# A change to a kernel

A Trainium2 kernel in raw Bass. Each change is traced through the code before it is run; then its result is given, and at the end why.

## The inputs

From the reference program:

~~~python
D_MODEL = 1024
BATCH = 1
SEQ = 256
DEPTH = 2
N_A = DEPTH // 2
N_B = DEPTH - N_A
CONV_WIDTH = 31
FFN_CONV_WIDTH = 3
D_FF = 2816
N_HEADS = 8
HEAD_DIM = D_MODEL // N_HEADS
WINDOWS = (128, 512, 2048)
DILATIONS = (1, 4, 16)
N_GROUPS = len(WINDOWS)
Q_WIDTH = N_GROUPS * N_HEADS * HEAD_DIM
BLOCK = 128
EPS = 1e-6
NEG_INF = -1e30
DEPTH_2 = 1
GRID_W = 64
CTX_LEN = 256
NH_M = 4
DQK_M = D_MODEL // 8
DV_M = D_MODEL // 4
MLSTM_CHUNK = 128
NH_D = 8
DH_D = D_MODEL // 16
Q_BLOCK = 128
ROPE_BASE = 10000.0
N_EXPERTS = 32
TOP_K = 4
D_FF_2 = D_MODEL
SWIGLU_LIMIT = 7.0
SWIGLU_ALPHA = 1.702
EXPERT_BLOCK = 128
NORM_EPS = 1e-6
SPLIT_SIZES = (NH_M * DQK_M, NH_M * DQK_M, NH_M * DV_M, 4 * NH_M, NH_M * DV_M,
               NH_D * 2 * DH_D, NH_D * 2 * DH_D, NH_D * 2 * DH_D, D_MODEL, D_MODEL)
IN_COLS = sum(SPLIT_SIZES)
_drawn_inputs = setup_inputs
def setup_inputs(seed=0):
    out = dict(first_inputs(seed))
    for name, value in second_inputs(seed + 1).items():
        if name != "x":
            out[name + "_2"] = value
    return out
def setup_inputs(seed=0):
    import zlib
    import numpy as np
    out = dict(_drawn_inputs(seed))
    spreads = {}
    factors = {'ffn_post_g': 3.363,
     'cm_b_in': 4.267,
     'cm_ln_b': 4.022,
     'kv_norm_g': 3.891,
     'ffn_dw_b': 4.194,
     'ctx_2': 2.962,
     'ada_b_2': 4.351,
     'norm1_g_2': 8.0,
     'norm2_g_2': 8.0,
     'mlstm_gate_b_2': 2.883,
     'mlstm_norm_g_2': 121.211,
     'diff_lambda_2': 8.0,
     'diff_norm_g_2': 40.819,
     'router_b_2': 36.247,
     'exp_b1_2': 38.282,
     'exp_b2_2': 200.0,
     'final_norm_g_2': 26.968}
    for name, (base, spread) in spreads.items():
        noise = np.random.default_rng([zlib.crc32(name.encode()), seed]).standard_normal(out[name].shape)
        drawn = base * np.exp(spread * noise) if base else spread * noise
        out[name] = jnp.asarray(drawn.astype(out[name].dtype))
    for name, factor in factors.items():
        out[name] = (out[name] * factor).astype(out[name].dtype)
    return out
~~~

## The kernel

This version passes the check below. Parts that the changes do not touch are left out, as marked.

~~~python
from contextlib import ExitStack
import numpy as np
import concourse.bass as bass
from concourse import mybir
P = 128
T = 256
D = 1024
KT = D // P
D_FF = 2816
FT = D_FF // P
TAPS = 31
GROUPS = 3
# ... lines 13 to 25 left out
UNIT_BANKS = 3
STAT = 3
# ... lines 28 to 49 left out
FIRST_UNIT, SLABS_OF, UNITS_OF = {}, {}, {}
# ... lines 51 to 53 left out
    FIRST_UNIT[_n], SLABS_OF[_n], UNITS_OF[_n] = _u, _k, _w
# ... lines 55 to 130 left out
class Steps:
    def __init__(self, eng, sem):
        self.eng, self.sem, self.n, self.base = eng, sem, 0, 0
    def do(self, ins):
        self.n += 1
        ins.then_inc(self.sem, 1)
        return self.n
    def ended(self, upto=None):
        self.eng.wait_ge(self.sem, self.base + (self.n if upto is None else upto))
# ... lines 140 to 142 left out
def build(nc, d_x, d_ctx, d_par, d_con, d_mmask, d_rows, d_gatew, d_routerw, d_b1, d_b2, d_cond, d_dense, d_experts, d_out):
    ctx = ExitStack()
    with ctx:
# ... lines 146 to 148 left out
        for kind, count, stages in (
                ("sq", KT, norms + ["hm", "do", "n10", "n11"]), ("sum", 1, norms + ["n10", "n11"]),
                ("root", 1, norms + ["n10", "n11"]), ("x", KT, ["n1", "n3", "n6", "n8"]),
                ("h", KT, ["n0", "n2", "n4", "n5", "n7", "n11"]), ("h", KT, ["ln", "nc", "n9", "n10"]),
                ("p", KT, ["nc", "n9"]), ("tap", 2 * FT, ["ffn0", "ffn1"]), ("silu", FT, ["ffn0", "ffn1"]),
                ("act", FT, ["ffn0", "ffn1"]), ("cv", 2 * FT, ["ffn0", "ffn1"]), ("presum", KT - 1, ["n0", "n2", "n4", "n7", "nc", "n10"]),
# ... lines 155 to 158 left out
        def before(name):
            return shared.get(name, (name, 0))[1]
        def sem(name):
            name = shared.get(name, (name, 0))[0]
            if name not in sems:
                sems[name] = ctx.enter_context(nc.semaphore(name))
            return sems[name]
# ... lines 166 to 169 left out
        X = sb("X", KT * T)[:, :].rearrange("p (c t) -> p c t", c=KT)
# ... lines 171 to 176 left out
        banks = [ctx.enter_context(nc.psum_tensor(f"bank{i}", [P, 512], F32)) for i in range(8)]
        def C(name, n=128, at=0):
            return con[:, CON[name] + at:CON[name] + at + n]
        def par_col(name, i):
            return par[:, PAR[name] + i:PAR[name] + i + 1]
# ... lines 182 to 184 left out
        def tiles(ap, c):
            return ap.rearrange("p (c t) -> p c t", c=c)
        ident, ones = C("ident"), C("ones")
        H = tiles(area(0, 2048), KT)
        SQ = tiles(area(2048, 2048), KT)
        RS = area(4096, 512)
        TMP = area(4608, 1024)
        NB = 5632
# ... lines 193 to 198 left out
        Y = tiles(area(NB + 4864, 2048), KT)
# ... lines 200 to 257 left out
        SR = [area(MO + 64 + 64 * i, 64) for i in range(9)]
# ... lines 259 to 265 left out
        MOD = tiles(small[:, 0:96], 48)
        EPS_COL = small[:, 120:121]
        EPS_D = small[:, 96:97]
        EPS_M = small[:, 97:98]
        RCOL = small[:, 98:100]
# ... lines 271 to 290 left out
        def unit_ready(eng, u):
            eng.wait_ge(sem(f"unit{u % UNIT_BANKS}"), u // UNIT_BANKS + 1)
        def unit_half(eng, u, halves):
            eng.wait_ge(sem(f"read{u % UNIT_BANKS}"), 2 * (u // UNIT_BANKS) + halves)
        def read_sem(u):
            return sem(f"read{u % UNIT_BANKS}")
# ... lines 297 to 371 left out
        def _(sp):
            sp.dma_start(X, d_x).then_inc(sem("x_in"), 16)
# ... lines 374 to 443 left out
            for c in range(0, KT, 2):
                sp.wait_ge(sem("n11_h"), before("n11_h") + c + 2)
                sp.dma_start(d_out[:, c:c + 2, :], H[:, c:c + 2, :]).then_inc(sem("out_done"), 16)
            sp.wait_ge(sem("out_done"), 64)
        @block.tensor
        def _(pe):
            def keep_busy(u, count):
                for _ in range(count):
                    nc.tensor.matmul(half_of(u, 1), ident, C("ident", T), start=True, stop=True)
            def product(u, g, src, token_major=False, wait_chunk=None, busy=0):
# ... lines 454 to 457 left out
                if wait_chunk:
                    keep_busy(u, busy)
                    for k in range(KT):
                        wait_chunk(k)
                        for j in range(2):
                            ins = nc.tensor.matmul(half_of(u, j), w[:, k, j * P:(j + 1) * P], src[:, k, :],
                                                   start=(k == 0 and j == 0), stop=(k == KT - 1), skip_group_check=True)
                    ins.then_inc(sem(f"unit{u % UNIT_BANKS}"), 1)
# ... lines 466 to 475 left out
                ins.then_inc(sem(f"unit{u % UNIT_BANKS}"), 1)
            def stage(name, src, ready=None, token_major=False, first=0, count=None, busy=0):
                n = SLABS_OF[name] if count is None else count
                for i in range(first, first + n):
                    wait = (lambda k: pe.wait_ge(sem(ready), before(ready) + k + 1)) if ready and i == first else None
                    product(FIRST_UNIT[name] + i, SLAB_AT[name, i], src, token_major, wait, busy)
            def half_product(o, g, j):
                w = slab(g).rearrange("p (k n) -> p k n", k=KT)
                for k in range(KT):
                    ins = nc.tensor.matmul(o, w[:, k, j * P:(j + 1) * P], H[:, k, :], start=(k == 0), stop=(k == KT - 1))
                return ins
            def gate_half(n):
                name, i, j = ("go", "ga")[n // 8], n % 8 // 2, n % 2
                u, g = FIRST_UNIT[name] + i, SLAB_AT[name, i]
                if j == 0:
                    slab_loaded(pe, g)
                    unit_half(pe, u - UNIT_BANKS, 2)
                ins = half_product(half_of(u, j), g, j)
                if j:
                    ins.then_inc(sem(f"unit{u % UNIT_BANKS}"), 1)
            def gb_half(n):
# ... lines 497 to 500 left out
                half_product(banks[STAT][:, (n % 2) * T:(n % 2 + 1) * T], g, n % 2).then_inc(sem("gb_done"), 1)
            def stat(name, half, mat, sq=SQ, first=0, end=KT):
                for c in range(first, end):
                    pe.wait_ge(sem(name + "_sq"), before(name + "_sq") + c + 1)
                    ins = nc.tensor.matmul(banks[STAT][:, half * T:(half + 1) * T], mat, sq[:, c, :],
                                           start=(c == 0), stop=(c == KT - 1))
                if end == KT:
                    ins.then_inc(sem(name + "_sum"), 1)
            def presummed(name, half=1):
# ... lines 510 to 515 stand in the diff
                        pe.wait_ge(sem(name + "_sq"), before(name + "_sq") + c + 1)
                    else:
                        pe.wait_ge(sem(name + "_part"), before(name + "_part") + KT - 3)
                    ins = nc.tensor.matmul(banks[STAT][:, 0:T], mean, SQ[:, c, :], start=(n == 0), stop=(n == 2))
                ins.then_inc(sem(name + "_sum"), 1)
            def ffn_out(layer, stat_name):
                name = f"ffn{layer}_out"
                split = SLABS_OF[name] - 2
                for i in range(split):
# ... lines 525 to 527 left out
                    for kk in range(2):
                        k = 2 * i + kk
                        pe.wait_ge(sem(f"ffn{layer}_act"), before(f"ffn{layer}_act") + k + 1)
                        for m in range(KT):
                            ins = nc.tensor.matmul(
                                banks[WORK + m // 2][:, (m % 2) * T:(m % 2 + 1) * T],
                                w[:, kk, m * P:(m + 1) * P], F_ACT[:, k, :],
                                start=(k == 0 and m % 2 == 0), stop=False, skip_group_check=True)
# ... lines 536 to 539 left out
                for m in range(KT):
                    for k in range(2 * split, FT):
                        w = slab(SLAB_AT[name, k // 2]).rearrange("p (k n) -> p k n", k=2)
                        ins = nc.tensor.matmul(acc(m), w[:, k % 2, m * P:(m + 1) * P], F_ACT[:, k, :],
                                               start=False, stop=(k == FT - 1), skip_group_check=True)
# ... lines 545 to 548 left out
                part_summed(stat_name)
            def attention():
                def scores(h):
                    if h:
                        pe.wait_ge(sem("att_masked"), 4 * h)
                    else:
                        for i in range(GROUPS):
                            unit_half(pe, FIRST_UNIT["q"] + i, 2)
# ... lines 557 to 570 left out
                for h in range(HEADS):
# ... lines 572 to 598 left out
                    for g in range(GROUPS):
                        for kt in range(2):
                            v = V_T[:, kt, (g * HEADS + h) * P:(g * HEADS + h + 1) * P]
                            ins = nc.tensor.matmul(o[:, P:T], v, A_PT[:, (2 * g + kt) * P:(2 * g + kt + 1) * P],
                                                   start=(g == 0 and kt == 0), stop=(g == 2 and kt == 1),
                                                   skip_group_check=True)
                    ins.then_inc(sem("att_pv"), 1)
                first_o(KT - 1, KT)
            def first_o(first, end):
                u, g = FIRST_UNIT["o"], SLAB_AT["o", 0]
                w = slab(g).rearrange("p (k n) -> p k n", k=KT)
                slab_loaded(pe, g)
                for k in range(first, end):
                    pe.wait_ge(sem("att_out"), k + 1)
                    for j in range(2):
                        ins = nc.tensor.matmul(half_of(u, j), w[:, k, j * P:(j + 1) * P], MERGED[:, k, :],
                                               start=(k == 0 and j == 0), stop=(k == KT - 1), skip_group_check=True)
                if end == KT:
                    ins.then_inc(sem(f"unit{u % UNIT_BANKS}"), 1)
            mean = C("mean1024")
            pe.wait_ge(sem("x_in"), 16)
            for _ in range(3):
                nc.tensor.matmul(half_of(0, 1), X[:, 0, 0:P], X[:, 0, :], start=True, stop=True)
# ... lines 622 to 626 left out
            product(FIRST_UNIT["cm_in"], SLAB_AT["cm_in", 0], XG, False, first_chunk)
            stage("cm_in", XG, first=1, count=1)
            stage("cm_in", H, "n0_h", first=2, count=6)
# ... lines 630 to 642 left out
            conv_taps(5, banks[WORK + 3][:, 0:T], TAPS - PE_TAPS, 0)
            conv_taps(6, banks[WORK + 1][:, 0:T], 0, PE_TAPS)
            for c in range(4):
                channel_sum(c)
            conv_taps(7, banks[WORK + 2][:, 0:T], 0, PE_TAPS + TAPS)
            for c in range(4, KT):
                ins = channel_sum(c)
# ... lines 650 to 657 stand in the diff
            stage("kv", H, "n4_h", count=1, busy=5)
            presummed("n4")
            stage("kv", H, first=1, count=9)
            pe.wait_ge(sem("n4_r"), 1)
            for t in range(2):
                ins = nc.tensor.transpose(banks[STAT][:, t * P:(t + 1) * P], RS[:, T + t * P:T + (t + 1) * P], ident)
            ins.then_inc(sem("n4_rt"), 1)
            stage("kv", H, first=10, count=2)
            stage("kv", H, token_major=True, first=12, count=12)
# ... lines 667 to 674 stand in the diff
            stage("ffn1_in", H, first=11, count=11)
            ffn_out(1, "n8")
            def two(name, token_major=False):
                for i in range(SLABS_OF[name]):
                    for half, (src, h) in enumerate(((UC, "nc_h"), (H, "n9_h"))):
                        pe.wait_ge(sem(h), before(h) + KT)
                        product(FIRST_UNIT[name] + 2 * i + half, SLAB_AT[name, i], src, token_major)
            pe.wait_ge(sem("nc_h"), before("nc_h") + KT)
            product(FIRST_UNIT["mk"], SLAB_AT["mk", 0], UC)
            stat("n9", 0, mean)
            product(FIRST_UNIT["mk"] + 1, SLAB_AT["mk", 1], UC)
            product(FIRST_UNIT["mk"] + 2, SLAB_AT["mk", 0], H,
                    wait_chunk=lambda k: pe.wait_ge(sem("n9_h"), before("n9_h") + k + 1))
            product(FIRST_UNIT["mk"] + 3, SLAB_AT["mk", 1], H)
            pe.wait_ge(sem("n8_x"), before("n8_x") + KT)
            pe.wait_ge(sem("gatew_in"), 16)
            for t in range(4):
                src = (UC, H)[t // 2]
# ... lines 693 to 696 left out
            stage("mq", H)
            pe.wait_ge(sem("logf"), 1)
            for d, (tri, order) in enumerate(((C("upto"), (0, 1, 2, 3)), (C("from_"), (1, 0, 3, 2)))):
                for n, t in enumerate(order):
                    o = banks[5][:, 8 * t + 4 * d:8 * t + 4 * d + 4]
                    for i in range(n + 1):
                        ins = nc.tensor.matmul(o, tri if i == n else ones, LF[:, order[i], 4 * d:4 * d + 4],
# ... lines 704 to 707 left out
            for t in range(4):
                ins = nc.tensor.transpose(banks[6][0:8, t * P:(t + 1) * P], RR[:, t, :], ident)
            ins.then_inc(sem("rr_t"), 1)
            stage("dq", H)
# ... lines 712 to 714 left out
            def turned(r, c):
                if r:
                    pe.wait_ge(sem("rope"), c + 2)
                for t in (c, c + 1):
                    ins = nc.tensor.matmul(acc(t), C("rot"), DQ[:, t, :] if r == 0 else DK[:, t, T:], start=True, stop=True)
# ... lines 720 to 845 left out
            def token_sums(name, c, first, last):
                pe.wait_ge(sem(name + "_sq"), before(name + "_sq") + c + 1)
                for t in range(2):
                    ins = nc.tensor.matmul(banks[0][:, t:t + 1], SQ[:, c, t * P:(t + 1) * P], C("mean1024", 1),
                                           start=(first and t == 0), stop=last, skip_group_check=True)
                if last:
                    ins.then_inc(sem(name + "_sum"), 1)
# ... lines 853 to 898 left out
            nc.tensor.matmul(banks[1][:, 0:64], C("before"), SR[0], start=True, stop=False, skip_group_check=True)
# ... lines 900 to 902 left out
            nc.tensor.matmul(banks[0][:, 64:96], ones, SR[0][:, 32:64], start=False, stop=True).then_inc(sem("loads"), 1)
# ... lines 904 to 1002 left out
            for t in range(2):
                ins = nc.tensor.transpose(banks[2][0:EXPERTS, t * P:(t + 1) * P], SR[1][:, 32 * t:32 * t + 32], ident)
# ... lines 1005 to 1016 left out
            for _ in range(2):
                nc.tensor.matmul(banks[2][:, 0:T], ident, C("ident", T), start=True, stop=True)
            pe.wait_ge(sem("n11_diag"), 1)
            nc.tensor.matmul(banks[1][:, 0:T], ones, NDIAG, start=True, stop=True).then_inc(sem("n11_wide"), 1)
        @block.scalar
        def _(act):
            def square(name, src, ready=None, sq=SQ, first=0, end=KT):
                for c in range(first, end):
                    if ready:
                        act.wait_ge(sem(ready), before(ready) + c + 1)
                    nc.scalar.activation(sq[:, c, :], src(c), ACT.Square).then_inc(sem(name + "_sq"), 1)
            def root_table(name):
                if before(name + "_root"):
                    act.wait_ge(sem(name + "_root"), before(name + "_root"))
                nc.scalar.activation(small[:, 121:122], EPS_COL, ACT.Sqrt)
            def root(name, half):
# ... lines 1033 to 1038 stand in the diff
                    nc.scalar.activation(H[:, c, :], X[:, c, :], ACT.Copy, scale=par_col(*gain(c))).then_inc(sem(name + "_h"), 1)
                    nc.scalar.activation(SQ[:, c, :], X[:, c, :], ACT.Square).then_inc(sem(name + "_sq"), 1)
            def squared_acc(layer, name):
                for c in range(0, KT, 2):
                    if c < KT - 2:
                        act.wait_ge(sem(f"ffn{layer}_acc"), before(f"ffn{layer}_acc") + c + 2)
                    else:
                        slabs_done = f"ffn{layer}_out_slab"
                        act.wait_ge(sem(slabs_done), before(slabs_done) + FT // 2)
                    for i in (c, c + 1):
                        nc.scalar.activation(SQ[:, i, :], acc(i), ACT.Square).then_inc(sem(name + "_sq"), 1)
            def ffn_in(layer, beside=None):
                name = f"ffn{layer}_in"
                for j in range(FT + 1):
                    if beside:
                        beside(j)
                    if j < FT:
                        u = FIRST_UNIT[name] + j
                        unit_half(act, u, 2)
                        if j >= 2:
                            act.wait_ge(sem(f"ffn{layer}_act"), before(f"ffn{layer}_act") + j - 1)
                        for half, buf in ((0, F_CA), (1, F_CG)):
                            c = half * FT + j
                            nc.scalar.activation(buf[:, j % 2, :], F_U[j % 2][:, half, :], ACT.Identity,
                                                 bias=par_col("ffn_dw_b", layer * 44 + c),
                                                 scale=par_col("ffn_dw", (layer * 3 + 2) * 44 + c))\
# ... lines 1065 to 1069 left out
            def attention():
                def exps(h):
                    S, Pm, sm = A_S[h % 2], A_P[h % 2], A_SM[h % 2]
                    for i, (a, b) in enumerate(((0, 768), (768, 1152))):
# ... lines 1074 to 1076 left out
                        nc.scalar.activation(Pm[:, a:b], S[:, a:b], ACT.Exp, bias=sm[:, 2 + i:3 + i],
# ... lines 1078 to 1095 left out
            for c in range(KT):
                nc.scalar.activation(XG[:, c, :], X[:, c, :], ACT.Copy, scale=par_col("mix_pre", c)).then_inc(sem("n0_g"), 1)
            square("n0", lambda c: X[:, c, :])
            root("n0", 0)
            act.wait_ge(sem("par_in"), 16)
            for j in range(8):
                u = FIRST_UNIT["cm_in"] + j
                if j < 2:
                    unit_half(act, u, 2)
                    nc.scalar.activation(SG[:, j, :], SG[:, j, :], ACT.Sigmoid, bias=par_col("cm_b_in", 8 + j))\
                        .then_inc(sem("cm_gate"), 1)
                else:
                    unit_ready(act, u)
                    nc.scalar.activation(G[:, j, TAPS - 1:], half_of(u, 0), ACT.Identity,
                                         bias=par_col("cm_b_in", j)).then_inc(read_sem(u), 1)
                    nc.scalar.activation(SG[:, j, :], half_of(u, 1), ACT.Sigmoid,
                                         bias=par_col("cm_b_in", 8 + j)).then_inc(read_sem(u), 1)
                for n in range(9 * j, min(9 * j + 9, PE_TAPS + 2 * TAPS)):
# ... lines 1114 to 1117 left out
                    nc.scalar.activation(o, ident, ACT.Copy, scale=par_col("cm_dw", k * 8 + c)).then_inc(sem("diag"), 1)
            root_table("ln")
            for c in (6, 7):
                act.wait_ge(sem("conv_pe"), c - 4)
                nc.scalar.activation(U[:, c, :], banks[WORK + c - 5][:, 0:T], ACT.Identity, bias=par_col("cm_dw_b", c))\
                    .then_inc(sem("conv_act"), 1)
            square("ln", lambda c: U[:, c, :], "ln_centred")
            root("ln", 1)
            for c in range(KT):
                act.wait_ge(sem("ln_scaled"), c + 1)
                nc.scalar.activation(H[:, c, :], U[:, c, :], ACT.Silu, bias=par_col("cm_ln_b", c),
                                     scale=par_col("cm_ln_g", c)).then_inc(sem("ln_h"), 1)
            act.wait_ge(sem("cond_in"), 16)
            for v in range(2):
                nc.scalar.activation(CSR[:, v, :], CSR[:, v, :], ACT.Silu).then_inc(sem("silu_c"), 1)
            root_table("n1")
            for i in range(4):
                u = FIRST_UNIT["cm_out"] + i
                unit_ready(act, u)
                for j in (2 * i, 2 * i + 1):
                    nc.scalar.activation(SQ[:, j, :], half_of(u, j % 2), ACT.Square,
                                         bias=par_col("cm_b_out", j)).then_inc(sem("n1_sq"), 1)
# ... lines 1140 to 1146 stand in the diff
            root_table("n3")
            squared_acc(0, "n3")
            root("n3", 0)
            scaled("n4", "n3_x", lambda c: ("kv_norm", c))
            root("n4", 1)
            for c in range(KT):
                nc.scalar.activation(SQ[:, c, :], X[:, c, :], ACT.Copy, scale=par_col("mix_pre", 8 + c)).then_inc(sem("n5_h"), 1)
            act.wait_ge(sem("rcol"), 1)
            for i in range(12, 24):
                u = FIRST_UNIT["kv"] + i
                unit_ready(act, u)
                for j in range(2):
                    nc.scalar.activation(kvq(i, j), half_of(u, j), ACT.Copy, scale=RCOL[:, j:j + 1]).then_inc(read_sem(u), 1)
            attention()
            root_table("n6")
            for i in range(4):
                u = FIRST_UNIT["o"] + i
                unit_ready(act, u)
                for j in (2 * i, 2 * i + 1):
# ... lines 1166 to 1172 stand in the diff
                if j == 3:
                    act.wait_ge(sem("ctx_in"), 16)
                    act.wait_ge(sem("n7_sum"), before("n7_sum") + 1)
                if 3 <= j < 7:
                    square("nc", lambda c: CT[:, c, :], first=2 * j - 6, end=2 * j - 4)
                if j == 12:
                    root("nc", 0)
                if 16 <= j < 20:
                    shifted("nc", 1, 0, UC, first=2 * j - 32, end=2 * j - 30)
            def shifted(name, v, m, dst, first=0, end=KT):
                for c in range(first, end):
                    act.wait_ge(sem(name + "_p"), before(name + "_p") + c + 1)
                    nc.scalar.activation(dst[:, c, :], dst[:, c, :], ACT.Identity, bias=MOD[:, m + c, v:v + 1])\
# ... lines 1186 to 1189 left out
            root("n8", 0)
# ... lines 1191 to 1197 left out
            square("n9", lambda c: X[:, c, :], "n8_x")
            root("n9", 0)
            shifted("n9", 0, 0, H)
# ... lines 1201 to 1206 left out
            nc.scalar.activation(AB, AB, ACT.Ln, bias=ONE_COL).then_inc(sem("f_ln"), 1)
            take(4, len(second))
            def raw_gate(n):
                name, i = ("go", "ga")[n // 4], n % 4
                u = FIRST_UNIT[name] + i
# ... lines 1212 to 1215 left out
            def raw_gb(n):
                act.wait_ge(sem("gb_done"), n + 1)
                nc.scalar.activation(GB[:, n, :], banks[STAT][:, (n % 2) * T:(n % 2 + 1) * T], ACT.Tanh, scale=0.5)\
# ... lines 1219 to 1222 left out
            for h in range(4):
                act.wait_ge(sem("m_nm"), h + 1)
                for i in range(4):
                    nc.scalar.activation(ME[:, i, :], ME[:, i, :], ACT.Exp, bias=NM[:, i:i + 1]).then_inc(sem("m_exp"), 1)
# ... lines 1227 to 1279 left out
            for i in range(4):
                for c in (2 * i, 2 * i + 1):
                    unit_half(act, FIRST_UNIT["wo"] + i, c % 2 + 1)
                    nc.scalar.activation(SQ[:, c, :], X[:, c, :], ACT.Square).then_inc(sem("n10_sq"), 1)
                for c in (2 * i, 2 * i + 1):
                    nc.scalar.activation(H[:, c, :], X[:, c, :], ACT.Copy, scale=GS2[:, c:c + 1]).then_inc(sem("n10_h"), 1)
            act.wait_ge(sem("n10_sum"), before("n10_sum") + 1)
            nc.scalar.activation(RCOL, banks[0][:, 0:2], ACT.Sqrt, bias=EPS_COL).then_inc(sem("n10_root"), 1)
            act.wait_ge(sem("n10_r"), 1)
            for n, b in enumerate((0, 2, 1, 3)):
                act.wait_ge(sem("u2_tr"), n + 1)
                nc.scalar.activation(U2T[:, b // 2, (b % 2) * 512:(b % 2 + 1) * 512], banks[4 + b][:, :], ACT.Copy,
                                     scale=RCOL[:, b // 2:b // 2 + 1]).then_inc(sem("u2_out"), 1)
            act.wait_ge(sem("top"), 1)
            for t in range(2):
                nc.scalar.activation(SR[1][:, 32 * t:32 * t + 32], SR[2][:, 32 * t:32 * t + 32], ACT.Exp,
                                     bias=SR[5][:, 4 + t:5 + t]).then_inc(sem("gate_exp"), 1)
            def spread(n, halves=(0, 1)):
                for b in halves:
                    act.wait_ge(sem("gathered"), n * 2 + (b + 1))
                    for c in range(4 * b, 4 * b + 4):
                        ins = nc.scalar.activation(XGT[:, c, :], banks[4 + b][:, (c % 4) * P:(c % 4 + 1) * P], ACT.Identity,
                                                   bias=MOD[:, 24 + c, 0:1])
# ... lines 1303 to 1331 left out
            nc.scalar.activation(small[:, 121:122], EPS_COL, ACT.Sqrt)
            for c in range(KT):
                act.wait_ge(sem("scat_read"), n_end * 4 + (3 + c // 2))
                nc.scalar.activation(SQ[:, c, :], X[:, c, :], ACT.Square).then_inc(sem("n11_sq"), 1)
            act.wait_ge(sem("n11_sum"), before("n11_sum") + 1)
            nc.scalar.activation(RCOL, banks[0][:, 0:2], ACT.Sqrt, bias=EPS_COL).then_inc(sem("n11_root"), 1)
        @block.vector
        def _(dve):
            me = Steps(dve, sem("dve_steps"))
            V = nc.vector
            def rstd(name, half):
                dve.wait_ge(sem(name + "_root"), before(name + "_root") + 1)
                r = RS[:, half * T:(half + 1) * T]
                me(V.reciprocal(r, r))
                return r
            def normed(name, r, gain, dst=H):
# ... lines 1348 to 1364 stand in the diff
                    if c > 1:
                        dve.wait_ge(sem(name + to), before(name + to) + c - 1)
                    V.tensor_tensor(SQ[:, 0, :], SQ[:, 0, :], SQ[:, c, :], ALU.add).then_inc(sem(name + to), 1)
            def ffn_in(layer, beside=None):
                name = f"ffn{layer}_in"
                for j in range(FT + 1):
                    if beside:
                        beside(j)
                    if j < FT:
                        u = FIRST_UNIT[name] + j
                        unit_ready(dve, u)
                        V.tensor_tensor(F_U[j % 2], tiles(ubank(u)[:, :], 2), both_halves(RS[:, T:2 * T]), ALU.mult)\
                            .then_inc(read_sem(u), 2)
                        for back in (1, 2):
                            for half, buf in ((0, F_CA), (1, F_CG)):
                                if back == 1:
                                    dve.wait_ge(sem(f"ffn{layer}_tap"), before(f"ffn{layer}_tap") + 2 * j + 2)
                                else:
                                    me.ended(me.n - 1 + half)
                                c = half * FT + j
                                o = buf[:, j % 2, back:T]
                                ins = V.scalar_tensor_tensor(
                                    o, F_U[j % 2][:, half, 0:T - back],
                                    par_col("ffn_dw", (layer * 3 + 2 - back) * 44 + c), o, ALU.mult, ALU.add)
                                if back == 1:
                                    me.do(ins)
# ... lines 1391 to 1396 left out
            def attention():
                mask = C("mask", 1152)
                dve.wait_ge(sem("tables_in"), 16)
                def masked(h):
# ... lines 1401 to 1404 left out
                    for a, b in ((0, 512), (512, 768), (768, 1024), (1024, 1152)):
                        V.scalar_tensor_tensor(S[:, a:b], banks[WORK + a // 512][:, a % 512:a % 512 + b - a],
                                               SCALE_A, mask[:, a:b], ALU.mult, ALU.add)\
# ... lines 1408 to 1449 left out
            V.memset(EPS_COL, EPS).then_inc(sem("eps_set"), 1)
# ... lines 1451 to 1458 left out
            def glu(j):
                unit_half(dve, FIRST_UNIT["cm_in"] + j, 2)
                if j < 2:
                    dve.wait_ge(sem("cm_gate"), j + 1)
                    V.scalar_tensor_tensor(G[:, j, TAPS - 1:], G[:, j, TAPS - 1:], par_col("cm_b_in", j), SG[:, j, :],
                                           ALU.add, ALU.mult).then_inc(sem("glu"), 1)
                    return
                V.tensor_tensor(G[:, j, TAPS - 1:], G[:, j, TAPS - 1:], SG[:, j, :], ALU.mult).then_inc(sem("glu"), 1)
            def conv(c, own=(TAPS, TAPS), between={}):
                dve.wait_ge(sem("glu"), c + 2)
                for k in range(TAPS):
                    for j in between.get(k, ()):
                        glu(j)
                    for i in range(2):
                        if k >= own[i]:
                            continue
                        w, src = par_col("cm_dw", k * 8 + c + i), G[:, c + i, k:k + T]
                        if k == 0:
                            me.do(V.tensor_scalar(U[:, c + i, :], src, w, par_col("cm_dw_b", c + i),
                                                  ALU.mult, ALU.add))
                            continue
                        if k > own[1]:
                            me.ended()
                        else:
                            me.ended(me.n - 1 if k < TAPS - 1 else me.n - 1 + i)
                        ins = V.scalar_tensor_tensor(U[:, c + i, :], src, w, U[:, c + i, :], ALU.mult, ALU.add)
                        if k < TAPS - 1:
                            me.do(ins)
# ... lines 1487 to 1500 left out
            V.tensor_tensor(U[:, 5, :], U[:, 5, :], banks[WORK + 3][:, 0:T], ALU.add).then_inc(sem("conv"), 1)
            dve.wait_ge(sem("ln_mean"), 1)
            for c in range(KT):
                V.tensor_tensor(U[:, c, :], U[:, c, :], banks[WORK][:, 0:T], ALU.subtract)\
                 .then_inc(sem("ln_centred"), 1)
            r = rstd("ln", 1)
            for c in range(KT):
# ... lines 1508 to 1514 stand in the diff
            dve.wait_ge(sem("silu_c"), 2)
            ada(0, ADA_EARLY)
            presum("n3", end=KT - 2, to="_part")
            residual("n3", rstd("n3", 0), acc, lambda c: ("ffn_post", c))
            presum("n4")
            r = RS[:, T:2 * T]
            dve.wait_ge(sem("n4_root"), before("n4_root") + 1)
            V.reciprocal(r, r).then_inc(sem("n4_r"), 1)
# ... lines 1523 to 1526 left out
            def q_out(i):
                scaled_unit(FIRST_UNIT["q"] + i, q_tiles(i))
            for i in range(34):
                if i < 12:
                    scaled_unit(FIRST_UNIT["kv"] + i, K_T[:, 2 * i:2 * i + 2, :])
                elif i >= 24:
                    q_out(i - 24)
                if i == 10:
                    dve.wait_ge(sem("n4_rt"), 1)
                    V.tensor_copy(RCOL, tiles(banks[STAT][:, 0:2 * P], 2)[:, :, 0]).then_inc(sem("rcol"), 1)
                n = ADA_EARLY + i // 2
                if i % 2 and n < ADA_SLABS:
                    ada(n, n + 1)
# ... lines 1540 to 1546 stand in the diff
                dve.wait_ge(sem("ada_done"), ada_products(ADA_SLABS))
                for v in range(2):
                    me(V.tensor_tensor(MOD[:, 0:16, v], MOD[:, 0:16, v], par[:, PAR["ada_b"]:PAR["ada_b"] + 16], ALU.add))
                    me(V.scalar_tensor_tensor(GS1[:, :, v], MOD[:, 8:16, v], 1.0, par[:, PAR["norm1"]:PAR["norm1"] + 8],
                                              ALU.add, ALU.mult))
                dve.wait_ge(sem("rows_in"), 16)
                lam = rows[:, 0:256].rearrange("p (a b d) -> p a b d", a=2, b=2)
                me(V.tensor_tensor(tiles(LW, 2), lam[:, :, 0, :], lam[:, :, 1, :], ALU.mult))
                V.tensor_reduce(LAM[:, 0:2], tiles(LW, 2), AX.X, ALU.add).then_inc(sem("lam_dot"), 1)
            def context_norm(j):
# ... lines 1557 to 1560 left out
                if j == 14:
                    rstd("nc", 0)
                if 15 <= j < 19:
                    modulated("nc", RS[:, 0:T], CT, lambda c: GS1[:, c, 1:2], UC, first=2 * j - 30, end=2 * j - 28)
            def modulated(name, r, src, gain, dst, first=0, end=KT):
                for c in range(first, end):
                    V.scalar_tensor_tensor(dst[:, c, :], src[:, c, :], gain(c), r, ALU.mult, ALU.mult)\
                     .then_inc(sem(name + "_p"), 1)
            ffn_in(1, context_norm)
            presum("n8", end=KT - 2, to="_part")
            residual("n8", rstd("n8", 0), acc, lambda c: ("ffn_post", 8 + c))
# ... lines 1572 to 1578 left out
            modulated("n9", rstd("n9", 0), X, lambda c: GS1[:, c, 0:1], H)
            dve.wait_ge(sem("lam_exp"), 1)
            me(V.tensor_tensor(LAM[:, 4:5], LAM[:, 2:3], LAM[:, 3:4], ALU.subtract))
            me(V.tensor_scalar(LAM[:, 5:6], LAM[:, 4:5], -1.0, -LAM_INIT, ALU.mult, ALU.add))
            take(0, 4)
            dve.wait_ge(sem("gates"), 1)
            me(V.tensor_tensor(GT, tiles(banks[4][:, 0:64], 4),
                               rows[:, 256:272].unsqueeze(1).to_broadcast([P, 4, 16]), ALU.add))
# ... lines 1587 to 1608 left out
            for i in range(8):
                r = i // 4
                for c in (2 * (i % 4), 2 * (i % 4) + 1):
# ... lines 1612 to 1618 left out
                    V.tensor_tensor(x, x, t, ALU.add).then_inc(sem("rope"), 1)
# ... lines 1620 to 1622 left out
            for h in range(4):
# ... lines 1624 to 1648 left out
                for q in range(2):
                    me.ended(me.n - 1 + q)
                    V.scalar_tensor_tensor(MP[:, q, :], ME[:, 2 * q + 1, :], REC[:, 2 * q + 1:2 * q + 2], MP[:, q, :],
                                           ALU.mult, ALU.add).then_inc(sem("m_p"), 1)
# ... lines 1653 to 1659 left out
            def root_turned(i):
                dve.wait_ge(sem("hm_root"), i // 2 + 1)
                r = RSM[:, i * T:(i + 1) * T]
                V.reciprocal(r, r).then_inc(sem("hm_r"), 1)
# ... lines 1664 to 1667 left out
            def out_gated(c):
                dve.wait_ge(sem("hm_normed"), c + 1)
                unit_half(dve, FIRST_UNIT["go"] + c // 2, 2)
                V.scalar_tensor_tensor(HM[:, c, :], GO[:, c, :], 1.0, HM[:, c, :], ALU.add, ALU.mult).then_inc(sem("a_out"), 1)
            d_max(0)
            for h in range(HEADS):
# ... lines 1674 to 1681 left out
                for q in range(2):
                    me.ended(me.n - 1 + q)
                    V.scalar_tensor_tensor(DP[b][:, q, :], DP[b][:, 2 + q, :], DREC[b][:, 2 + q:3 + q], DP[b][:, q, :],
                                           ALU.mult, ALU.add).then_inc(sem("d_a"), 1)
# ... lines 1686 to 1724 left out
            for c in range(KT):
# ... lines 1726 to 1733 left out
                V.tensor_tensor(YM[:, c, :], YM[:, c, :], t[:, c % 4, :], ALU.add).then_inc(sem("ym"), 1)
# ... lines 1735 to 1754 left out
            V.reciprocal(RCOL, RCOL).then_inc(sem("n10_r"), 1)
# ... lines 1756 to 1782 left out
            V.tensor_tensor(SR[0], SR[4], SR[8], ALU.add).then_inc(sem("chosen"), 1)
# ... lines 1784 to 1812 left out
            V.scalar_tensor_tensor(NEXT, full, 3.0 * CAP, SR[5][:, 18:19], ALU.is_gt, ALU.add).then_inc(sem("extra"), 1)
# ... lines 1814 to 1822 left out
            def one_hot(p):
                for e in range(2):
                    V.tensor_copy(ONEH[:, :, e * CAP:(e + 1) * CAP], by_row[:, :, bass.ds(p * 2 + e, 1)]
                                  .to_broadcast([P, 4, CAP])).then_inc(sem("hot"), 1)
            dve.wait_ge(sem("sel"), 1)
            MOE_STEPS = 6
            def squares_paired(c):
                dve.wait_ge(sem("n11_sq"), before("n11_sq") + c + 2)
                V.tensor_tensor(SQ[:, c, :], SQ[:, c, :], SQ[:, c + 1, :], ALU.add).then_inc(sem("n11_pairs"), 1)
# ... lines 1832 to 1880 left out
            V.tensor_tensor(tiles(NDIAG, 2), ident.unsqueeze(1).to_broadcast([P, 2, P]),
                            RCOL.unsqueeze(2).to_broadcast([P, 2, P]), ALU.mult).then_inc(sem("n11_diag"), 1)
# ... lines 1883 to 1938 left out
~~~

## The check

Each version is built for the chip and then run in the instruction-level simulator with its race detector on. The run must end, and the outputs must be finite and agree with the reference within bounds. A version can fail by a data race, a semaphore race, a deadlock, NaN or inf, wrong values, a read of memory that it has not written, or a refusal by the build. The simulator fills memory that was never written with NaN and refuses most reads of bytes that still belong to an earlier tile.

## Change 1, to the kernel above

~~~diff
--- before.py
+++ after.py
@@ -510,6 +510,19 @@
                 pe.wait_ge(sem(name + "_presum"), before(name + "_presum") + KT - 1)
                 nc.tensor.matmul(banks[STAT][:, half * T:(half + 1) * T], mean, SQ[:, 0, :], start=True, stop=True)\
                     .then_inc(sem(name + "_sum"), 1)
+            def part_spread(name, u):
+                pe.wait_ge(sem(name + "_part"), before(name + "_part") + KT - 3)
+                for c in (0, KT - 2, KT - 1):
+                    if c:
+                        pe.wait_ge(sem(name + "_sq"), before(name + "_sq") + c + 1)
+                    for t in range(2):
+                        ins = nc.tensor.matmul(banks[STAT][:, t:t + 1], SQ[:, c, t * P:(t + 1) * P], C("mean1024", 1),
+                                               start=(c == 0 and t == 0), stop=(c == KT - 1), skip_group_check=True)
+                ins.then_inc(sem(name + "_sum"), 1)
+                unit_half(pe, u - UNIT_BANKS, 2)
+                keep_busy(u, 2)
+                pe.wait_ge(sem(name + "_diag"), 1)
+                nc.tensor.matmul(banks[STAT][:, 0:T], ones, RS[:, 0:T], start=True, stop=True).then_inc(sem(name + "_wide"), 1)
             def part_summed(name):
                 for n, c in enumerate((0, KT - 2, KT - 1)):
                     if c:
@@ -650,8 +663,8 @@
             ins.then_inc(sem("ln_mean"), 1)
             stat("ln", 1, mean)
             stage("cm_out", H, "ln_h", busy=6)
-            part_summed("n1")
-            stage("ffn0_in", H, "n2_h", count=1, busy=5)
+            part_spread("n1", FIRST_UNIT["ffn0_in"])
+            stage("ffn0_in", H, "n2_h", count=1, busy=3)
             presummed("n2")
             stage("ffn0_in", H, first=1, count=21)
             ffn_out(0, "n3")
@@ -667,8 +680,8 @@
             stage("q", SQ, "n5_h", count=10)
             attention()
             stage("o", MERGED, first=1, count=3)
-            part_summed("n6")
-            stage("ffn1_in", H, "n7_h", count=1, busy=5)
+            part_spread("n6", FIRST_UNIT["ffn1_in"])
+            stage("ffn1_in", H, "n7_h", count=1, busy=3)
             presummed("n7")
             stage("ffn1_in", H, first=1, count=10)
             presummed("nc", 0)
@@ -1033,6 +1046,9 @@
                 act.wait_ge(sem(name + "_sum"), before(name + "_sum") + 1)
                 nc.scalar.activation(RS[:, half * T:(half + 1) * T], banks[STAT][:, half * T:(half + 1) * T],
                                      ACT.Sqrt, bias=EPS_COL).then_inc(sem(name + "_root"), 1)
+            def root_cols(name):
+                act.wait_ge(sem(name + "_sum"), before(name + "_sum") + 1)
+                nc.scalar.activation(RCOL, banks[STAT][:, 0:2], ACT.Sqrt, bias=EPS_COL).then_inc(sem(name + "_root"), 1)
             def scaled(name, ready, gain):
                 for c in range(KT):
                     act.wait_ge(sem(ready), before(ready) + c + 1)
@@ -1140,7 +1156,7 @@
                 for j in (2 * i, 2 * i + 1):
                     nc.scalar.activation(Y[:, j, :], half_of(u, j % 2), ACT.Identity,
                                          bias=par_col("cm_b_out", j)).then_inc(read_sem(u), 1)
-            root("n1", 0)
+            root_cols("n1")
             scaled("n2", "n1_x", lambda c: ("ffn_pre", c))
             root("n2", 1)
             ffn_in(0)
@@ -1166,7 +1182,7 @@
                     nc.scalar.activation(SQ[:, j, :], half_of(u, j % 2), ACT.Square).then_inc(sem("n6_sq"), 1)
                 for j in (2 * i, 2 * i + 1):
                     nc.scalar.copy(Y[:, j, :], half_of(u, j % 2)).then_inc(read_sem(u), 1)
-            root("n6", 0)
+            root_cols("n6")
             scaled("n7", "n6_x", lambda c: ("ffn_pre", 8 + c))
             root("n7", 1)
             def context_norm(j):
@@ -1348,17 +1364,29 @@
                 for c in range(KT):
                     V.scalar_tensor_tensor(dst[:, c, :], X[:, c, :], par_col(*gain(c)), r, ALU.mult,
                                            ALU.mult).then_inc(sem(name + "_h"), 1)
+            def rstd_spread(name):
+                dve.wait_ge(sem(name + "_root"), before(name + "_root") + 1)
+                me(V.reciprocal(RCOL, RCOL))
+                V.tensor_tensor(tiles(RS[:, 0:T], 2), ident.unsqueeze(1).to_broadcast([P, 2, P]),
+                                RCOL.unsqueeze(2).to_broadcast([P, 2, P]), ALU.mult).then_inc(sem(name + "_diag"), 1)
+                dve.wait_ge(sem(name + "_wide"), 1)
+                return banks[STAT][:, 0:T]
             def residual(name, r, y, gain):
                 t = tiles(TMP, 4)
-                for c in range(KT + 1):
-                    if c < KT:
-                        if c >= 4:
-                            dve.wait_ge(sem(name + "_x"), before(name + "_x") + c - 3)
-                        me.do(V.scalar_tensor_tensor(t[:, c % 4, :], y(c), par_col(*gain(c)), r, ALU.mult, ALU.mult))
-                    if c:
-                        me.ended(me.n - (c < KT))
-                        V.tensor_tensor(X[:, c - 1, :], X[:, c - 1, :], t[:, (c - 1) % 4, :], ALU.add)\
-                         .then_inc(sem(name + "_x"), 1)
+                def scaled_by(c):
+                    if c >= 4:
+                        dve.wait_ge(sem(name + "_x"), before(name + "_x") + c - 3)
+                    me.do(V.scalar_tensor_tensor(t[:, c % 4, :], y(c), par_col(*gain(c)), r, ALU.mult, ALU.mult))
+                def added(c, upto):
+                    me.ended(upto)
+                    V.tensor_tensor(X[:, c, :], X[:, c, :], t[:, c % 4, :], ALU.add).then_inc(sem(name + "_x"), 1)
+                scaled_by(0)
+                added(0, me.n)
+                scaled_by(1)
+                for c in range(2, KT):
+                    scaled_by(c)
+                    added(c - 1, me.n - 1)
+                added(KT - 1, me.n)
             def presum(name, first=1, end=KT, to="_presum"):
                 for c in range(first, end):
                     dve.wait_ge(sem(name + "_sq"), before(name + "_sq") + c + 1)
@@ -1508,7 +1536,7 @@
                 V.tensor_tensor(U[:, c, :], U[:, c, :], r, ALU.mult).then_inc(sem("ln_scaled"), 1)
             presum("n1", end=KT - 2, to="_part")
             units_read(dve, "cm_out")
-            residual("n1", rstd("n1", 0), lambda c: Y[:, c, :], lambda c: ("mix_post", c))
+            residual("n1", rstd_spread("n1"), lambda c: Y[:, c, :], lambda c: ("mix_post", c))
             presum("n2")
             rstd("n2", 1)
             ffn_in(0)
@@ -1540,7 +1568,7 @@
             attention()
             presum("n6", end=KT - 2, to="_part")
             units_read(dve, "o")
-            residual("n6", rstd("n6", 0), lambda c: Y[:, c, :], lambda c: ("mix_post", 8 + c))
+            residual("n6", rstd_spread("n6"), lambda c: Y[:, c, :], lambda c: ("mix_post", 8 + c))
             presum("n7")
             rstd("n7", 1)
             def first_shift():
~~~

### Trace

1. Hunks in order.
 - PE gains `part_spread`: [P,1] sums into `banks[STAT]` columns 0 and 1, `_sum` +1, two filler matmuls in unit bank `u`, a wait on `_diag`, then `ones` × `RS[:, 0:T]` into `banks[STAT][:, 0:T]`, with `_wide` +1.
 - PE calls it for n1 and n6; the filler of the first ffn product drops from 5 to 3.
 - ACT gains `root_cols`: `RCOL` (small 98:100) from STAT columns 0:2, `_root` +1. It replaces `root` for n1 and n6.
 - DVE gains `rstd_spread`: reciprocal of `RCOL`, a diagonal into `RS[:, 0:T]`, `_diag` +1, a wait on `_wide`, and a PSUM AP returned.
 - `residual` is reordered through `scaled_by` and `added`, for every caller.
 - DVE calls `rstd_spread` for n1 and n6.

2. Does the small sum compute the right values? The stationary operand is `SQ[:, c, t*P:(t+1)*P]`, [128 channels, 128 tokens], and the moving one is a mean column [128,1]. The output is [128 tokens, 1] in column t. The c values are 0, 6 and 7. SQ chunk 0 holds the sum of chunks 0 to 5 after `presum("n1", end=KT - 2)`, whose increments number 5 = `KT - 3`, the value waited for. c=6 waits for `_sq` 7 and c=7 for 8. All eight chunks enter once.

3. Are the accumulate bits right with two columns of one bank? Trip one has c=0, t=0, start=True, which clears the bits of the whole bank on all four quadrants (PSUM page of the Trainium skill). Then c=0, t=1 without start finds a clear bit and overwrites. For c=6 and 7 both bits are set, so both columns add. STAT's other half holds the old ln sum; only its bits are lost. `token_sums` has the same start form. Matmuls complete in program order, so the increment on the last covers all six.

4. Does the broadcast give the right layout? `RS[p, t, j] = ident[p, j] * RCOL[p, t]`. The product with `ones` gives out[i, t*128+j] = RCOL[j, t], the value for token t*128+j on every partition, provided `ones` is a matrix of 1.0. `NDIAG` and `n11_wide` rely on the same form, so the value closes.

5. Chain of waits for n1: PE `_sum` → ACT `root_cols` → `_root` → DVE reciprocal → `_diag` → PE → `_wide` → DVE. PE waits before `_diag` only for `_part`, `_sq` and `unit_half(pe, u - UNIT_BANKS, 2)`. With four units in cm_out directly before ffn0_in, u-3 is cm_out's second unit. Its two reads are ACT's `Y` writes, which precede `root_cols` in ACT's order. For n6, `o` has the same shape. No cycle appears.

6. Semaphore values: `_sum` still gains one per norm and `_root` one, so `before(...) + 1` stays right for the shared names. The next `_sum` (n2) follows `n2_presum`, hence the residual, hence ACT's n1 read. `_diag` and `_wide` are waited for with 1 under bare names. `sem` creates a fresh semaphore unless `shared` lists the name, and the visible shared kinds include neither. Four semaphores are added; the total cannot be formed from the printed lines.

7. Who else touches STAT while DVE reads it in the residual? The next PE write there is `presummed("n2")`, after `n2_presum` reaches 7. DVE issues those presums after all residual instructions and increments on completion, and the VectorE queue is FIFO. Between them PE writes only unit banks (filler and the first ffn product). ACT reads STAT for `root("n2", 1)` after the n2 sum. ACT's `[:, 0:2]` read ended before `_root`, so the wide write cannot collide with it. For n6, `presummed("n7")` takes that place, and `presummed("nc", 0)` follows it on PE. The bank conflict closes on `n2_presum` and `n7_presum`.

8. Does the filler in bank u disturb anything? `keep_busy(u, 2)` writes `half_of(u, 1)` with start=True after the wait on u-3. The product then fills again and starts with start=True at k=0, j=0. The garbage is overwritten, since that start clears the bank's bits and j=1, k=0 overwrites.

9. RS[:, 0:T]: ACT used to write it after `_sum`; DVE now writes it later in the same chain, so earlier readers that were ordered remain ordered. Its new PE read precedes the next writers, `root("n3", 0)` after `n3_sum` and `root("nc", 0)` after `nc_sum`; both sums come later from PE. `root("n2", 1)` and `root("n7", 1)` write the other half. This closes.

10. RCOL: at n1 ACT writes, DVE inverts in place under `me(...)`, then reads. The next writer is DVE's `tensor_copy` at kv trip i=10, behind DVE's wait for `n1_wide`, which PE raises after waiting for `n1_diag`. ACT reads it for kv units 12 to 23 after `rcol`, and ACT itself writes it at n6 afterwards, behind its wait for `n6_sum`, which PE raises after its `unit_half` waits for those units' reads. At n10 ACT writes again after sums that depend on n6. No reader of the n4 value remains at n6. `MOD` ends at column 96 and `EPS_D` and `EPS_M` are columns 96 and 97, so those neighbours are clear.

11. Operands: the residual's first op has in0 = Y (SBUF), a par column scalar, in1 = STAT (PSUM), so only one PSUM tensor input. n3 and n8 keep `acc` in PSUM with `r` from SBUF via unchanged `rstd`. ACT's fp32 PSUM read into fp32 SBUF is legal, and so is a one-column matmul output. GpSimd and DMA are not involved.

12. `residual` by hand: scaled 0, added 0 (wait n), scaled 1; c=2: scaled 2, added 1 with wait n-1, which is scaled 1's step; c=4: scaled 4 waits `_x` ≥ before+1, while adds 0, 1 and 2 are issued, so it can be met, and it protects slot 0; c=7: scaled 7 waits for 4 while adds 0 to 5 are issued, then added 6; finally added 7 waits n. Eight scales and eight adds in channel order. `_x` still counts 8 and increments per chunk in order, so ACT's `scaled` reads the right X.

13. Is `SQ` overwritten early? `scaled("n2", ...)` writes SQ chunk 0 only after `n1_x` 1, which follows `_wide`, which follows the six PE reads in PE's order. This holds at n6 as well.

14. Are `ident` and `ones` loaded by n1? `ident` is read by ACT for the `diag` matrices and by PE before, and DVE is ordered behind those through `conv_pe` results and `n1_root`. `ones` is the open item: its printed uses are all late (`tri if i == n else ones`, `loads`, `n11_wide`), and a separate load `tables_in` exists, waited for by DVE only in `attention`. The CON layout and the con DMA lines are left out. `C("ident", T)` shows only that the 128 columns after `ident` are available early. Whether `ones` is in the early part cannot be settled; no printed line shows a fault.

15. Weighing: arithmetic, bank use, buffer reuse and counts close. The riskiest new access is DVE's long read of `banks[STAT][:, 0:T]`, closed by PE's wait on `n2_presum` / `n7_presum`. The residual risks are the load of `ones` before n1 and the semaphore total, both in left-out lines. The forecast is a pass.

Verdict before the run: it passes the check (chance of passing: 79 in 100).

### Result

The version passed the check. It also gave the right result on a Trainium2 chip.

## Why change 1 passed

A near version failed with a data race:

~~~text
PsumBankConflict: PSUM bank conflict (core 0): Activation READ(bank3) and the earlier PE WRITE(bank3) both use PSUM bank 3, partitions 0-31, and nothing orders them: the earlier instruction is PE instruction #296 and engine Activation is only synchronized with PE instructions through #294.
Prior Instruction I-1486 :  PE Matmult out=[dt.float32@bank3_set+256:[[512, 128], [1, 256]]] in=[dt.float32@con_set:[[3136, 128], [1, 256]], dt.float32@con_set:[[3136, 128], [1, 128]]] start_tensor_calc=True stop_tensor_calc=True tile_size=(128, 128) tile_position=(0, 0) 
[cut]
~~~

From that version to this one:

~~~diff
--- before.py
+++ after.py
@@ -511,5 +511,5 @@
                 nc.tensor.matmul(banks[STAT][:, half * T:(half + 1) * T], mean, SQ[:, 0, :], start=True, stop=True)\
                     .then_inc(sem(name + "_sum"), 1)
-            def part_spread(name):
+            def part_spread(name, u):
                 pe.wait_ge(sem(name + "_part"), before(name + "_part") + KT - 3)
                 for c in (0, KT - 2, KT - 1):
@@ -520,6 +520,6 @@
                                                start=(c == 0 and t == 0), stop=(c == KT - 1), skip_group_check=True)
                 ins.then_inc(sem(name + "_sum"), 1)
-                for _ in range(2):
-                    nc.tensor.matmul(banks[STAT][:, T:2 * T], ident, C("ident", T), start=True, stop=True)
+                unit_half(pe, u - UNIT_BANKS, 2)
+                keep_busy(u, 2)
                 pe.wait_ge(sem(name + "_diag"), 1)
                 nc.tensor.matmul(banks[STAT][:, 0:T], ones, RS[:, 0:T], start=True, stop=True).then_inc(sem(name + "_wide"), 1)
@@ -664,5 +664,5 @@
             stat("ln", 1, mean)
             stage("cm_out", H, "ln_h", busy=6)
-            part_spread("n1")
+            part_spread("n1", FIRST_UNIT["ffn0_in"])
             stage("ffn0_in", H, "n2_h", count=1, busy=3)
             presummed("n2")
@@ -681,5 +681,5 @@
             attention()
             stage("o", MERGED, first=1, count=3)
-            part_spread("n6")
+            part_spread("n6", FIRST_UNIT["ffn1_in"])
             stage("ffn1_in", H, "n7_h", count=1, busy=3)
             presummed("n7")
~~~

The place most easily broken is the PE filler between `_sum` and the wait on `_diag`. At that moment ACT, released by `_sum`, runs `nc.scalar.activation(RCOL, banks[STAT][:, 0:2], ACT.Sqrt, bias=EPS_COL)` on bank 3.

The near version put the filler into `banks[STAT][:, T:2 * T]`. Its message names an Activation read of bank3 against a PE write at `bank3_set+256` with moving and stationary operands from `con_set`, which fits `ident` and `C("ident", T)`. ACT was synchronized with PE through #294, and the write is #296. The increment sits on the last sum matmul, so the filler follows it with nothing ordering it against the read. Disjoint columns do not help: the PSUM page sets the rule by bank and quadrant, and gives the collision as a hardware error.

In this version `unit_half(pe, u - UNIT_BANKS, 2)` waits until the earlier unit in that bank is read, and `keep_busy(u, 2)` writes `half_of(u, 1)`, a unit bank. The next PE write to STAT, the `ones` product, follows `pe.wait_ge(sem(name + "_diag"), 1)`, which comes after DVE's `_root` wait and so after ACT's read. DVE's later reads of STAT end before `presummed` writes there, through `_presum`.

The trace in hindsight. The forecast was right. Steps 5, 7 and 8 decided it: the filler waits for `u - UNIT_BANKS` and writes a unit bank, the wide product waits for `_diag`, and `presummed` waits for all seven presums, which DVE issues after the residual. Step 7 puts the filler in unit banks but does not mark that choice as the protection of ACT's `RCOL` read. 

Step 14 rested on left-out lines, the load of `ones`, and step 6 on an unprinted semaphore total; the pass settles both for this build. The chip run gave the right result too.

To carry over. When filler matmuls are added after a semaphore increment that releases another engine's PSUM read, check that they write a different bank from that read, not merely other columns, and that the bank's earlier readers have been waited for.
